# A change to a kernel

A Trainium2 kernel in Tile for eight cores. Each change is traced through the code before it is run; then its result is given, and at the end why.

## The inputs

From the reference program:

~~~python
D_MODEL = 1024
BATCH = 1
SEQ = 1024
DEPTH = 2
POOL_WINDOWS = (2, 4, 8, 16)
POOL_GROUP = D_MODEL // 8
POOL_WIDTH = POOL_GROUP * len(POOL_WINDOWS)
SSM_D_INNER = D_MODEL
SSM_HEAD_DIM = 64
SSM_HEADS = SSM_D_INNER // SSM_HEAD_DIM
SSM_GROUPS = 2
SSM_STATE = 128
SSM_CONV = 4
SSM_CHUNK = 128
SSM_CONV_DIM = SSM_D_INNER + 2 * SSM_GROUPS * SSM_STATE
EVEN_IN = POOL_WIDTH + SSM_D_INNER + SSM_CONV_DIM + SSM_HEADS
EVEN_MIX = POOL_WIDTH + SSM_D_INNER
FOX_HEADS = 8
FOX_HEAD_DIM = 64
FOX_WIDTH = FOX_HEADS * FOX_HEAD_DIM
MLA_HEADS = 8
MLA_NOPE = 64
MLA_ROPE = 32
MLA_V = 64
MLA_Q_RANK = 512
MLA_KV_RANK = 256
ROPE_THETA = 10000.0
ODD_IN = 3 * FOX_WIDTH + FOX_HEADS + MLA_Q_RANK + MLA_KV_RANK + MLA_ROPE
ODD_MIX = FOX_WIDTH + MLA_HEADS * MLA_V
ATTN_BLOCK = 128
D_FF = -(-8 * D_MODEL // (3 * 256)) * 256
DEEPNORM_ALPHA = (2 * DEPTH) ** 0.25
DEEPNORM_BETA = (8 * DEPTH) ** -0.25
N_EVEN = (DEPTH + 1) // 2
N_ODD = DEPTH // 2
LN_EPS = 1e-5
RMS_EPS = 1e-6
~~~

The reference program's inputs, by name, type and shape, before any split over the cores:

~~~text
x: bfloat16 [1, 1024, 1024]
even_w_in: bfloat16 [1, 1024, 3088]
pool_w: bfloat16 [1, 4, 128, 128]
pool_scale: bfloat16 [1, 512]
conv_w: bfloat16 [1, 4, 1536]
conv_b: bfloat16 [1, 1536]
dt_bias: bfloat16 [1, 16]
a_log: bfloat16 [1, 16]
d_skip: bfloat16 [1, 16]
ssm_norm_w: bfloat16 [1, 1024]
even_w_out: bfloat16 [1, 1536, 1024]
odd_w_in: bfloat16 [1, 1024, 2344]
fgate_b: bfloat16 [1, 8]
q_norm_w: bfloat16 [1, 512]
w_uq: bfloat16 [1, 512, 768]
kv_norm_w: bfloat16 [1, 256]
w_ukv: bfloat16 [1, 256, 1024]
odd_w_out: bfloat16 [1, 1024, 1024]
ffn_w_gate: bfloat16 [2, 1024, 2816]
ffn_w_up: bfloat16 [2, 1024, 2816]
ffn_w_down: bfloat16 [2, 2816, 1024]
ln_mix_g: bfloat16 [2, 1024]
ln_mix_b: bfloat16 [2, 1024]
ln_ffn_g: bfloat16 [2, 1024]
ln_ffn_b: bfloat16 [2, 1024]
~~~

## The kernel

This version passes the check below. Parts that the changes do not touch are left out, as marked.

~~~python
from contextlib import ExitStack
import numpy as np
import ml_dtypes
import concourse.bass as bass
from concourse import mybir
from concourse.replica_groups import PhysicalAddress, get_dma_mask_from_physical, logical_to_physical_core_id
BF = mybir.dt.bfloat16
H = mybir.dt.float16
F32 = mybir.dt.float32
ACT = mybir.ActivationFunctionType
OP = mybir.AluOpType
AX = mybir.AxisListType
ALPHA = float((2 * 2) ** 0.25)
G8 = [list(range(8))]
LN_EPS = 1e-5
RMS_EPS = 1e-6
BIG = -1.0e30
INFLIGHT = 3
NLOC = 6
def input_shard_spec():
    return {}
def _consts():
# ... lines 23 to 39 left out
    for first in range(2):
        for g, w in enumerate((2, 4, 8, 16)):
            for t in range(128):
                cnt = min(t + 1, w) if first == 0 else w
                for s in range(t - w + 1, t + 1):
                    if s >= 0:
# ... lines 46 to 52 left out
    ang = np.arange(1024, dtype=np.float32)[:, None] * freqs[None, :]
    c["rope"] = np.concatenate([np.cos(ang), np.sin(ang)], axis=1).astype(np.float32)
    return c
def kernel(tc, ins, outs):
    nc = tc.nc
# ... lines 58 to 61 left out
    V, S, P, PE = nc.vector, nc.scalar, nc.gpsimd, nc.tensor
    with (
        tc.sbuf_pool(name="cp", bufs=1) as cp,
        tc.sbuf_pool(name="wp", bufs=18) as wp,
        tc.sbuf_pool(name="cm", bufs=1) as cm,
# ... lines 67 to 69 left out
    ):
        xbig = cm.tile([128, 8192], H, name="xbig")
        hr = [cm.tile([128, 8, 128], H, name="hr%d" % j) for j in range(2)]
        yo = cm.tile([128, 8, 128], H, name="yo")
        rdt = cm.tile([128, 8, 4], F32, name="rdt")
        rlf = cm.tile([128, 8, 1], F32, name="rlf")
# ... lines 76 to 84 left out
        def exchange(*parts, mode="rearrange"):
            done = []
            for d, s_, pat in parts:
                sem = free_sems.pop(0)
                done.append((sem, cc.remote_dma_broadcast_einops(d, s_, remote_sem=sem, **{mode: pat}), d))
            trig = cc.triggers[-1]
            for sem, n, d in done:
                cc.wait_inc(sem, n, acquire=[d])
            return trig
        sb_even = tc.sbuf_pool(name="even", bufs=1)
        sb = sb_even.__enter__()
        def bank(shape=(128, 512), dt=F32, p=ppa):
            return p.tile(list(shape), dt, name="bank", tag="bank")
        def bankb(shape=(128, 512), dt=F32):
            return bank(shape, dt, ppb)
        wdma = []
        gate = []
        def hold(inst, skip=0):
            gate[:] = [[inst, skip]]
        def wdep(inst):
            if len(wdma) >= INFLIGHT:
                tc.add_manual_dep(inst.ins, wdma[-INFLIGHT].ins.name,
                                  mybir.DependencyInfo(mybir.DependencyClass.Sync, mybir.DependencyReason.DATA),
                                  reason="bounded weight stream")
            if gate and gate[0][1] > 0:
                gate[0][1] -= 1
            elif gate:
                tc.add_manual_dep(inst.ins, gate.pop(0)[0].ins.name,
                                  mybir.DependencyInfo(mybir.DependencyClass.Sync, mybir.DependencyReason.DATA),
                                  reason="weight stream held behind an exchange")
            wdma.append(inst)
        def after_w(inst):
            tc.add_manual_dep(inst.ins, wdma[-2].ins.name,
                              mybir.DependencyInfo(mybir.DependencyClass.Sync, mybir.DependencyReason.DATA),
                              reason="behind the weight stream")
        def load_w(src, rows, c0, c1, r0=0, eng=None):
            n = c1 - c0 if isinstance(c0, int) else 256
            cols = slice(c0, c1) if isinstance(c0, int) else bass.ds(c0, n)
            t = wp.tile([128, rows, n], BF, name="w", tag="w")
            wdep((eng or nc.sync).dma_start(out=t[:], in_=src[r0 * 128:(r0 + rows) * 128, cols].rearrange("(k p) n -> p k n", p=128)))
            return t
        S.preload_act_table_set("natural_log_exp_and_others")
        W = ins["even_w_in"][0]
        w_c = load_w(W, 8, 2816, 3088, eng=nc.scalar)
        pk_ = cp.tile([128, 4, 128], BF, name="pk_")
        nc.scalar.dma_start(out=pk_[:], in_=dr["pk"][:, :].rearrange("p (a b) -> p a b", a=4))
        ident, trib, maskA, maskB = (pk_[:, j, :] for j in range(4))
        wj = cp.tile([128, 512], BF, name="wj")
        V.memset(wj[:], 0.0)
        vec = cp.tile([32, 128], BF, name="vec")
        vcw = cp.tile([48, 128], BF, name="vcw")
        nc.scalar.dma_start(out=vcw[:], in_=ins["conv_w"][0].rearrange("k (t p) -> (k t) p", p=128))
        cbr = cp.tile([1, 1536], BF, name="cbr")
        nc.scalar.dma_start(out=cbr[:], in_=ins["conv_b"][0:1, :])
        one_r = cp.tile([1, 128], BF, name="one_r")
        V.memset(one_r[:], 1.0)
        V.memset(vec[:], 0.0)
        mhalf = cp.tile([128, 1], F32, name="mhalf")
        V.memset(mhalf[:], -0.5)
        ones_b = cp.tile([128, 1], BF, name="ones_b")
        V.memset(ones_b[:], 1.0)
        ones_f = cp.tile([128, 128], F32, name="ones_f")
        V.memset(ones_f[:], 1.0)
        def warm(n):
            wb = bank()
            for _ in range(n):
                PE.matmul(wb[:], wj[:, 0:128], wj[:], start=True, stop=True)
        warm(10)
        ahl = sb.tile([128, 128], BF, name="ahl")
        nahl = sb.tile([128, 128], BF, name="nahl")
        sel = cp.tile([128, 16, 128], BF, name="sel")
        for t_ in (ahl, nahl, sel):
            V.memset(t_[32:64], 0.0)
            V.memset(t_[64:128], 0.0)
        identh = cp.tile([128, 128], H, name="identh")
        V.tensor_copy(out=identh[:], in_=ident)
        tri = cp.tile([128, 128], F32, name="tri")
        V.tensor_copy(out=tri[:], in_=trib)
        xo = sb.tile([128, 1024], BF, name="xo")
        xh = sb.tile([16, 1024], BF, name="xh")
        x = ins["x"]
        nc.sync.dma_start(out=xo[:], in_=x[0, bass.ds(pid * 128, 128), :])
        nc.sync.dma_start(out=xh[:], in_=x[0, bass.ds(((pid + 7) % 8) * 128 + 112, 16), :])
        band = cp.tile([128, 4, 128], BF, name="band")
        bandh = cp.tile([16, 516], BF, name="bandh")
        fst = nc.s_assert_within((pid + 7) >> 3, 0, 1)
        nc.sync.dma_start(out=band[:], in_=dr["band"][bass.ds(fst, 1), 0:128, 0:512].rearrange("o p (g t) -> (o p) g t", g=4))
        nc.sync.dma_start(out=bandh[:], in_=dr["band"][bass.ds(fst, 1), 128:144, :].rearrange("o p t -> (o p) t"))
        w_b = load_w(W, 8, 2560, 2816)
        w_x = [load_w(W, 8, 1536 + 256 * j, 1792 + 256 * j) for j in range(2)]
        dtb = cp.tile([128, 16], BF, name="dtb")
        P.dma_start(out=dtb[:], in_=ins["dt_bias"][0:1, :].broadcast_to([128, 16]))
        alg = cp.tile([128, 16], BF, name="alg")
        P.dma_start(out=alg[:], in_=ins["a_log"][0:1, :].broadcast_to([128, 16]))
        P.dma_start(out=sel[0:32], in_=dr["sel"][:, :].rearrange("p (a b) -> p a b", a=16))
        R_NW, R_PS, R_QN, R_KN = 0, 8, 12, 16
        def vrow(r, n, src):
            P.dma_start(out=vec[r:r + n, :], in_=src)
        vrow(R_NW, 8, ins["ssm_norm_w"].rearrange("o (a p) -> (o a) p", p=128))
        vrow(R_PS, 4, ins["pool_scale"].rearrange("o (a p) -> (o a) p", p=128))
        vrow(R_QN, 4, ins["q_norm_w"].rearrange("o (a p) -> (o a) p", p=128))
        vrow(R_KN, 2, ins["kv_norm_w"].rearrange("o (a p) -> (o a) p", p=128))
        xTh = sb.tile([128, 8, 132], BF, name="xTh")
        xT = xTh[:, :, 4:132]
        pb = bank([128, 8, 128], BF)
        for k in range(8):
            PE.transpose(pb[:, k, :], xo[:, k * 128:(k + 1) * 128], ident)
        pv_ = bankb([128, 48], BF)
        PE.transpose(pv_[:], vcw[:], pk_[0:48, 0, 0:48])
        ph = bankb([128, 8, 4])
        for k in range(8):
            PE.matmul(ph[:, k, :], xh[:, k * 128:(k + 1) * 128], bandh[:, 512:516], start=True, stop=True)
        colc = cp.tile([128, 48], F32, name="colc")
        V.tensor_copy(out=colc[:], in_=pv_[:])
        V.tensor_copy(out=xTh[:, 0:4, 4:132], in_=pb[:, 0:4, :])
        S.copy(out=xTh[:, 4:8, 4:132], in_=pb[:, 4:8, :])
        V.tensor_copy(out=xTh[:, :, 1:4], in_=ph[:, :, 0:3])
        diag = sb.tile([128, 48, 128], BF, name="diag")
        def build_diag(eng, tile):
            for tap in range(4):
                j = tap * 12 + tile
                if eng is S:
                    S.mul(diag[:, j, :], ident, colc[:, j:j + 1])
                else:
                    V.tensor_scalar(diag[:, j, :], ident, colc[:, j:j + 1], None, OP.mult)
        xp = sb.tile([128, 8, 4, 128], H, name="xp")
        def pool_x(k, eng):
            pq = bankb([128, 4, 128])
            PE.matmul(pq[:], xo[:, k * 128:k * 128 + 128], band[:], start=True, stop=False)
            PE.matmul(pq[:], xh[:, k * 128:k * 128 + 128], bandh[:, 0:512], start=False, stop=True)
            eng(out=xp[:, k, :, :], in_=pq[:])
        build_diag(V, 10)
        build_diag(V, 11)
        pool_x(0, S.copy)
        sxbc = [sb.tile([128, 8, 128], H, name="sxbc%d" % j) for j in range(3)]
        pdt = bankb([128, 16])
        for k in range(8):
            PE.matmul(pdt[:], xT[:, k, :], w_c[:, k, 256:272], start=(k == 0), stop=(k == 7))
        sdt = sb.tile([128, 8, 4], F32, name="sdt")
        zt = sb.tile([128, 16], F32, name="zt")
        V.tensor_add(zt[:], pdt[:], dtb[:])
        za = sb.tile([128, 16], F32, name="za")
        V.scalar_tensor_tensor(out=za[:], in0=zt[:], scalar=-1.0, in1=zt[:], op0=OP.mult, op1=OP.max)
        S.activation(za[:], za[:], ACT.Exp, scale=-1.0)
        S.activation(za[:], za[:], ACT.Ln, bias=1.0)
        ea = sb.tile([128, 16], F32, name="ea")
        S.activation(ea[:], alg[:], ACT.Exp)
        V.scalar_tensor_tensor(out=sdt[:, :, 0:2], in0=zt[:].rearrange("p (s e) -> p s e", e=2), scalar=0.0,
                               in1=za[:].rearrange("p (s e) -> p s e", e=2), op0=OP.max, op1=OP.add)
        sdt_done = V.scalar_tensor_tensor(out=sdt[:, :, 2:4], in0=sdt[:, :, 0:2], scalar=-1.0,
                               in1=ea[:].rearrange("p (s e) -> p s e", e=2), op0=OP.mult, op1=OP.mult)
        exchange((rdt[:], sdt[:], "R p S e -> S p R e"))
        hold(sdt_done, 1)
        w_x += [load_w(W, 8, 1536 + 256 * j, 1792 + 256 * j) for j in range(2, 4)]
        w_z = [load_w(W, 8, 512 + 256 * j, 768 + 256 * j) for j in range(3)]
        E = sb.tile([128, 8, 2, 128], BF, name="E")
        ELf = sb.tile([128, 8, 2], F32, name="ELf")
        L = sb.tile([128, 8, 2, 128], BF, name="L")
        def decay_E(q):
            pe_ = bank([128, 4, 128])
            for i in range(4):
                PE.matmul(pe_[:, i, :], sel[:, 4 * q + i, :], ahl[:], start=True, stop=True)
            S.activation(E[:, 2 * q:2 * q + 2, :, :].rearrange("p a b t -> p (a b) t"), pe_[:], ACT.Exp)
            S.activation(ELf[:, 2 * q:2 * q + 2, :].rearrange("p a b -> p (a b)"), pe_[:, :, 127], ACT.Exp)
        def decay_L(q):
            pl = bankb([128, 4, 128])
            PE.matmul(pl[:], ident, maskB.unsqueeze(1).broadcast_to([128, 4, 128]), start=True, stop=False)
            PE.matmul(pl[:], nahl[:], sel[:, 4 * q:4 * q + 4, :], start=False, stop=False)
            for i in range(4):
                PE.matmul(pl[:, i, :], sel[:, 4 * q + i, :], ahl[:], start=False, stop=(i == 3))
            S.activation(L[:, 2 * q:2 * q + 2, :, :].rearrange("p a b t -> p (a b) t"), pl[:], ACT.Exp)
        sin = [sb.tile([128, 2, 132], H, name="sin%d" % j) for j in range(6)]
        def proj(w, j, eng):
            pp = bank([128, 2, 132])
            for m in range(2):
                for k in range(8):
                    PE.matmul(pp[:, m, 1:132], w[:, k, m * 128:m * 128 + 128], xTh[:, k, 1:132], start=(k == 0), stop=(k == 7))
            eng(out=sin[j][:, :, 1:132], in_=pp[:, :, 1:132])
        def conv(j):
            pc = bankb([128, 2, 128])
            for m in range(2):
                t0 = 2 * j + m
                PE.matmul(pc[:, m, :], cbr[:, t0 * 128:t0 * 128 + 128], one_r[:], start=True, stop=False)
                for tap in range(4):
                    PE.matmul(pc[:, m, :], diag[:, tap * 12 + t0, :], sin[j][:, m, 1 + tap:129 + tap], start=False, stop=(tap == 3))
            if j < 4:
                return S.activation(sxbc[0][:, 2 * j:2 * j + 2, :], pc[:], ACT.Silu)
            for m in range(2):
                S.activation(sxbc[j - 3][:, 4 * m:4 * m + 4, :], pc[:, m:m + 1, :].broadcast_to([128, 4, 128]), ACT.Silu)
        proj(w_c, 5, V.tensor_copy)
        pool_x(1, S.copy)
        for t0 in (8, 9):
            build_diag(S, t0)
        for t0 in (0, 1):
            build_diag(V, t0)
        proj(w_b, 4, V.tensor_copy)
        conv(5)
        for t0 in (2, 3):
            build_diag(V, t0)
        proj(w_x[0], 0, V.tensor_copy)
        conv(4)
        for q in range(2):
            P.tensor_tensor(diag[:, q * 12 + 4:q * 12 + 8, :], ident.unsqueeze(1).broadcast_to([128, 4, 128]),
                            colc[:, q * 12 + 4:q * 12 + 8].unsqueeze(2).broadcast_to([128, 4, 128]), OP.mult)
        exchange(*[(cin[j], sxbc[j][:], "R p S t -> S p R t") for j in (1, 2)])
        for q in range(2, 4):
            P.tensor_tensor(diag[:, q * 12 + 4:q * 12 + 8, :], ident.unsqueeze(1).broadcast_to([128, 4, 128]),
                            colc[:, q * 12 + 4:q * 12 + 8].unsqueeze(2).broadcast_to([128, 4, 128]), OP.mult)
        proj(w_x[1], 1, V.tensor_copy)
        pac = bankb([128, 16])
        PE.matmul(pac[:], tri[:], rdt[:, :, 2:4], start=True, stop=True)
        ah2 = sb.tile([128, 2, 16], BF, name="ah2")
        V.tensor_copy(out=ah2[:, 0, :], in_=pac[:])
        V.tensor_tensor(ah2[:, 1, :], pac[:], ah2[:, 0, :], OP.subtract)
        conv(0)
        conv(1)
        pat = bankb([32, 128], BF)
        PE.transpose(pat[:], ah2[:].rearrange("p a b -> p (a b)"), ident)
        V.tensor_copy(out=ahl[0:32], in_=pat[:])
        V.tensor_scalar(nahl[0:32], pat[:], -1.0, None, OP.mult)
        proj(w_x[2], 2, V.tensor_copy)
        pool_x(2, V.tensor_copy)
        conv(2)
        proj(w_x[3], 3, V.tensor_copy)
        xs_done = conv(3)
        exchange((cin[0], sxbc[0][:], "R p S t -> S p R t"))
        hold(xs_done)
        for q in range(4):
            decay_L(q)
            if q < 3:
                pool_x(3 + q, V.tensor_copy)
        dtc = sb.tile([128, 16], F32, name="dtc")
        V.tensor_copy(out=dtc[:].rearrange("p (c h) -> p c h", h=2), in_=rdt[:, :, 0:2])
        dd = sb.tile([128, 16], F32, name="dd")
        V.tensor_tensor(dd[:].unsqueeze(2), dtc[:].unsqueeze(2), L[:].rearrange("p c h t -> p (c h) t")[:, :, 127:128], OP.mult)
        dsk = cp.tile([128, 1], BF, name="dsk")
        for h in range(2):
            after_w(nc.sync.dma_start(out=dsk[64 * h:64 * h + 64, :],
                              in_=ins["d_skip"][0:1, bass.ds(pid * 2 + h, 1)].broadcast_to([64, 1])))
        w_z += [load_w(W, 8, 512 + 256 * j, 768 + 256 * j) for j in range(3, 4)]
        w_u = [load_w(W, 4, 0, 512, 4 * j) for j in range(2)]
        poolw = cp.tile([128, 4, 128], BF, name="poolw")
        after_w(nc.sync.dma_start(out=poolw[:], in_=ins["pool_w"][0].rearrange("g c d -> c g d")))
        wo = [load_w(ins["even_w_out"][0], 2, 0, 1024, 2 * j) for j in range(6)]
        rope = cp.tile([128, 32], F32, name="rope")
        after_w(nc.sync.dma_start(out=rope[:], in_=dr["rope"][bass.ds(pid * 128, 128), :]))
        def load_gb(g_row, b_row):
            rows = []
            for nm_, src_row in (("gb", g_row), ("bb", b_row)):
                t = cm.tile([128, 1024], H, name=nm_, tag="bcr", bufs=2)
                P.dma_start(out=t[:], in_=src_row.broadcast_to([128, 1024]))
                rows.append(t)
            return rows
        gb0 = load_gb(ins["ln_mix_g"][0:1, :], ins["ln_mix_b"][0:1, :])
        xs = xbig[:, 0:1024]
        xs3, Bm3, Cm3 = cin
        dskf = cp.tile([128, 1], F32, name="dskf")
        V.tensor_copy(out=dskf[:], in_=dsk[:])
        Bt = sb.tile([128, 8, 128], BF, name="Bt", tag="sxbc1")
        xdt = diag[:, 32:40, :].rearrange("p c (h d) -> p c h d", h=2)
        xdd = sb.tile([128, 8, 2, 64], BF, name="xdd", tag="sxbc2")
        xsT = diag[:, 40:48, :]
        cbm = sb.tile([128, 8, 128], BF, name="cbm")
        M = diag[:, 0:16, :].rearrange("p (c h) t -> p c h t", h=2)
        Ce = diag[:, 16:32, :].rearrange("p (c h) t -> p c h t", h=2)
        for q in range(2):
            pcb = bank([128, 4, 128])
            for i in range(4):
                c = 4 * q + i
                PE.matmul(pcb[:, i, :], Bm3[:, c, :], Cm3[:, c, :], start=True, stop=True)
            S.copy(out=cbm[:, 4 * q:4 * q + 4, :], in_=pcb[:])
        for q in range(2):
            decay_E(q)
# ... lines 358 to 360 left out
        V.tensor_copy(out=Bt[:], in_=pt[:])
# ... lines 362 to 364 left out
        for q in range(2):
            V.tensor_tensor(xdd[:, 4 * q:4 * q + 4].rearrange("p c h d -> p (c h) d"), pt2[:, 4 * q:4 * q + 4, :].rearrange("p c (h d) -> p (c h) d", h=2),
                            dd[:, 8 * q:8 * q + 8].unsqueeze(2).broadcast_to([128, 8, 64]), OP.mult)
        for q in range(2, 4):
            decay_E(q)
        P.tensor_tensor(Ce[:, :, 1, :], Cm3, E[:, :, 1, :], OP.mult)
        S.copy(out=xsT, in_=pt2[:])
        P.tensor_tensor(xdt.rearrange("p c h d -> p (c h) d"), xsT.rearrange("p c (h d) -> p (c h) d", h=2),
                        dtc[:].unsqueeze(2).broadcast_to([128, 16, 64]), OP.mult)
        def z_group(j):
            pz = bankb([128, 4, 128])
            for m in range(4):
                for k in range(8):
                    PE.matmul(pz[:, m, :], w_z[2 * j + m // 2][:, k, (m % 2) * 128:(m % 2) * 128 + 128], xT[:, k, :], start=(k == 0), stop=(k == 7))
            return pz
        def silu_z(j, pz):
            S.activation(sz[:, 4 * j:4 * j + 4, :], pz[:], ACT.Silu)
        def mmul(q):
            s_ = slice(4 * q, 4 * q + 4)
            V.tensor_tensor(M[:, s_, :, :], L[:, s_, :, :], cbm[:, s_, :].unsqueeze(2).broadcast_to([128, 4, 2, 128]), OP.mult)
        sz = sb.tile([128, 8, 128], H, name="sz")
        szw = sb.tile([128, 8, 128], H, name="szw")
        hst = [sb.tile([128, 2, 64], F32, name="hst%d" % c) for c in range(8)]
        hb = [sb.tile([128, 2, 64], BF, name="hb%d" % c) for c in range(8)]
        psts = []
        def states(q):
            pst = bank([128, 4, 2, 64])
            for i in range(4 - q):
                c = 4 * q + i
                PE.matmul(pst[:, i, :, :], Bt[:, c, :], xdd[:, c, :, :], start=True, stop=True)
            psts.append(pst)
        def step(c):
            if c == 0:
                V.tensor_copy(out=hst[1][:], in_=psts[0][:, 0, :, :])
            else:
                for h in range(2):
                    V.scalar_tensor_tensor(out=hst[c + 1][:, h, :], in0=hst[c][:, h, :], scalar=ELf[:, c, h:h + 1],
                                           in1=psts[c // 4][:, c % 4, h, :], op0=OP.mult, op1=OP.add)
            S.copy(out=hb[c + 1][:], in_=hst[c + 1][:])
        ysrc = sb.tile([128, 8, 128], H, name="ysrc", tag="sxbc0")
        def y_out(q):
            py = bank([128, 4, 128])
            for i in range(4):
                c = 4 * q + i
                for h in range(2):
                    o = py[64 * h:64 * h + 64, i, :]
                    if c > 0:
                        PE.matmul(o, hb[c][:, h, :], Ce[:, c, h, :], start=True, stop=False)
                    PE.matmul(o, xdt[:, c, h, :], M[:, c, h, :], start=(c == 0), stop=True)
            return V.scalar_tensor_tensor(out=ysrc[:, 4 * q:4 * q + 4, :].rearrange("p a t -> p (a t)"),
                                   in0=xs[:, 512 * q:512 * q + 512], scalar=dskf[:, 0:1],
                                   in1=py[:].rearrange("p a t -> p (a t)"), op0=OP.mult, op1=OP.add)
        states(0)
        states(1)
        for k in (6, 7):
            pool_x(k, S.copy)
        step(0)
        V.tensor_tensor(Ce[:, :, 0, :], Cm3, E[:, :, 0, :], OP.mult)
        mmul(0)
        for c in (1, 2, 3):
            step(c)
        pz0 = z_group(0)
        mmul(1)
        pvb = bankb([128, 32], BF)
        PE.transpose(pvb[:], vec[:], pk_[0:32, 0, 0:32])
        col = cp.tile([128, 32], F32, name="col")
        for c in (4, 5):
            step(c)
        silu_z(0, pz0)
        step(6)
        y_out(0)
        y_done = y_out(1)
        pd = bankb([128, 4, 128])
        for g in range(4):
            for k in range(8):
                PE.matmul(pd[:, g, :], w_u[k // 4][:, k % 4, g * 128:g * 128 + 128], xp[:, k, g, :], start=(k == 0), stop=(k == 7))
        yr = yo
        exchange((yr[:], ysrc[:], "R p S t -> S p R t"))
        hold(y_done)
        V.tensor_copy(out=col[:], in_=pvb[:])
        dT = sb.tile([128, 4, 128], H, name="dT")
        S.copy(out=dT[:], in_=pd[:])
        pz1 = z_group(1)
        pyp = bankb([128, 4, 128])
        for g in range(4):
            PE.matmul(pyp[:, g, :], poolw[:, g, :], dT[:, g, :], start=True, stop=True)
        ypT = sb.tile([128, 4, 128], H, name="ypT")
        V.tensor_tensor(ypT[:], pyp[:], col[:, R_PS:R_PS + 4].unsqueeze(2).broadcast_to([128, 4, 128]), OP.mult)
        silu_z(1, pz1)
        for j in range(2):
            s_ = slice(4 * j, 4 * j + 4)
            P.tensor_tensor(szw[:, s_], sz[:, s_], col[:, R_NW + 4 * j:R_NW + 4 * j + 4].unsqueeze(2).broadcast_to([128, 4, 128]), OP.mult)
        base = cm.tile([128, 1024], F32, name="base", tag="xr", bufs=2)
        pms = []
        for hf in range(2):
            pm = bankb()
            for g in range(4):
                PE.matmul(pm[:], ypT[:, g, :], wo[g // 2][:, g % 2, hf * 512:hf * 512 + 512], start=(g == 0), stop=(g == 3))
            pms.append(pm)
        def rstd_of(dst, src, eps, scale=1.0):
            V.tensor_scalar(dst, src, scale, eps, OP.mult, OP.add)
            P.tensor_tensor(dst, dst, mhalf[:], OP.pow)
        def ln_stats(st):
            mv = cm.tile([128, 2], F32, name="mv", bufs=2)
            V.bn_aggr(out=mv[:], in_=st[:].rearrange("p a b -> p (a b)"))
            rs = cm.tile([128, 1], F32, name="rs", bufs=2)
            rstd_of(rs[:], mv[:, 1:2], LN_EPS)
            return mv, rs
        def layer_norm(r, st, gb, bb):
            pbs = [bank([128, 4, 128], F32) for _ in range(2)]
            for c in range(8):
                PE.matmul(pbs[c // 4][:, c % 4, :], bb[:, c * 128:c * 128 + 128], identh[:], start=(c % 4 == 0), stop=False)
            warm(8)
            mv, rs = ln_stats(st)
            rg = cm.tile([128, 1024], H, name="rg")
# ... lines 480 to 482 left out
            dg = cm.tile([128, 2, 128], H, name="dg")
            V.tensor_scalar(dg[:, 0, :], identh[:], rs[:, 0:1], None, OP.mult)
            nb = cm.tile([128, 1], F32, name="nb", bufs=2)
            V.scalar_tensor_tensor(out=nb[:], in0=mv[:, 0:1], scalar=-1.0, in1=rs[:], op0=OP.mult, op1=OP.mult)
            V.tensor_scalar(dg[:, 1, :], identh[:], nb[:, 0:1], None, OP.mult)
            xT = cm.tile([128, 8, 128], H, name="xT", tag="xT", bufs=2)
            for c in range(8):
                PE.matmul(pbs[c // 4][:, c % 4, :], rg[:, c * 128:c * 128 + 128], dg[:, 0, :], start=False, stop=False)
                PE.matmul(pbs[c // 4][:, c % 4, :], gb[:, c * 128:c * 128 + 128], dg[:, 1, :], start=False, stop=(c % 4 == 3))
            V.tensor_copy(out=xT[:, 0:4, :], in_=pbs[0][:])
            xt_done = S.copy(out=xT[:, 4:8, :], in_=pbs[1][:])
            n = cm.tile([128, 1024], H, name="n")
            S.activation(n[:], r[:], ACT.Identity, scale=rs[:, 0:1], bias=nb[:, 0:1])
            def residual():
                xr = cm.tile([128, 1024], F32, name="xr", tag="xr", bufs=2)
                P.tensor_tensor(xr[:], n[:], gb[:], OP.mult)
                P.tensor_tensor(xr[:], xr[:], bb[:], OP.add)
                return xr
            return (xT, xt_done), residual
        def final_norm(r, st, gb, bb):
            mv, rs = ln_stats(st)
            nb = cm.tile([128, 1], F32, name="nb", bufs=2)
            V.scalar_tensor_tensor(out=nb[:], in0=mv[:, 0:1], scalar=-1.0, in1=rs[:], op0=OP.mult, op1=OP.mult)
            y = cm.tile([128, 1024], BF, name="y", tag="xr", bufs=2)
            n = cm.tile([128, 1024], H, name="n")
            S.activation(n[:, 512:], r[:, 512:], ACT.Identity, scale=rs[:, 0:1], bias=nb[:, 0:1])
            V.tensor_scalar(n[:, 0:512], r[:, 0:512], rs[:, 0:1], nb[:, 0:1], OP.mult, OP.add)
            for hf in range(2):
                s_ = slice(512 * hf, 512 * hf + 512)
                V.tensor_tensor(n[:, s_], n[:, s_], gb[:, s_], OP.mult)
                V.tensor_tensor(y[:, s_], n[:, s_], bb[:, s_], OP.add)
            return y
        fgb = cp.tile([128, 8], BF, name="fgb")
        w_fl = cp.tile([128, 8, 8], BF, name="w_fl")
        def load_fl():
            P.dma_start(out=fgb[:], in_=ins["fgate_b"][0:1, :].broadcast_to([128, 8]))
            P.dma_start(out=w_fl[:], in_=ins["odd_w_in"][0][:, 1536:1544].rearrange("(k p) n -> p k n", p=128))
        def ffn(l, xT_, residual, early=(), wtp=None):
            xT, xt_done = xT_
            wgt, wup, wdn = ins["ffn_w_gate"][l], ins["ffn_w_up"][l], ins["ffn_w_down"][l]
            fp = tc.sbuf_pool(name="ffn%d" % l, bufs=1, reuse_waits="tile")
            fb = fp.__enter__()
            hs = [fb.tile([128, 8, 128], H, name="hs%d" % j) for j in range(2)]
            wl = list(early)
            wl += [(load_w(wgt, 8, 256 * j, 256 * j + 256), load_w(wup, 8, 256 * j, 256 * j + 256)) for j in range(len(wl), NLOC // 2)]
            off = pid * 256 + NLOC * 128
            wds = {0: load_w(wdn, 2, 0, 1024, 0)}
            exchange(*[(xa[j], xT[:, 4 * j:4 * j + 4, :], "R p k t -> S p R k t") for j in range(2)], mode="repeat")
            if wtp is None:
                hold(xt_done, 1)
                wtp = (load_w(wgt, 8, off, None), load_w(wup, 8, off, None))
            else:
                wds.update({f: load_w(wdn, 2, 0, 1024, f) for f in range(2, 6, 2)})
                hold(xt_done)
            wds.update({f: load_w(wdn, 2, 0, 1024, f) for f in range(2, 22, 2) if f not in wds})
            xr = residual()
            hT = cm.tile([128, NLOC, 128], H, name="hT")
            for j in range(NLOC // 2):
                wg, wu = wl[j]
                pg = bankb([128, 4, 128])
                for m in range(4):
                    w = wg if m < 2 else wu
                    for k in range(8):
                        PE.matmul(pg[:, m, :], w[:, k, (m % 2) * 128:(m % 2) * 128 + 128], xT[:, k, :], start=(k == 0), stop=(k == 7))
                sg = cm.tile([128, 512], H, name="sgt", bufs=2)
                sgv = sg[:, 0:256].rearrange("p (a t) -> p a t", a=2)
                S.activation(sgv, pg[:, 0:2, :], ACT.Silu)
                V.tensor_tensor(hT[:, 2 * j:2 * j + 2, :], sgv, pg[:, 2:4, :], OP.mult)
            pd = [bank(), bank()]
            def down(n_, f, lt, hf):
                PE.matmul(pd[hf][:], lt, wds[f - f % 2][:, f % 2, hf * 512:hf * 512 + 512], start=(n_ == 0), stop=(n_ == 21))
# ... lines 554 to 556 left out
            for m in range(2):
                for hf in range(2):
                    pg = [bank([128, 4, 128]), bankb([128, 4, 128])]
                    for k in range(8):
                        for i in range(2):
                            PE.matmul(pg[i][:], wtp[i][:, k, m * 128:m * 128 + 128], xa[k // 4][:, 4 * hf:4 * hf + 4, k % 4, :],
                                      start=(k == 0), stop=(k == 7))
                    sg = cm.tile([128, 512], H, name="sgt", bufs=2)
                    sgv = sg[:].rearrange("p (a t) -> p a t", a=4)
                    S.activation(sgv, pg[0][:], ACT.Silu)
                    V.tensor_tensor(hs[m][:, 4 * hf:4 * hf + 4, :], sgv, pg[1][:], OP.mult)
                exchange((hr[m][:], hs[m][:], "R p S t -> S p R t"))
            nxt = load_gb(ins["ln_ffn_g"][l:l + 1, :], ins["ln_ffn_b"][l:l + 1, :])
            if l == 0:
                load_fl()
# ... lines 572 to 581 left out
            fp.__exit__(None, None, None)
            return out_ + (nxt,)
        def resid(pd, xr, scale=None):
            r = cm.tile([128, 1024], H, name="r")
            st = cm.tile([128, 2, 6], F32, name="st", bufs=2)
            for hf in range(2):
                s_ = slice(hf * 512, hf * 512 + 512)
                if scale is None:
                    V.scalar_tensor_tensor(out=r[:, s_], in0=xr[:, s_], scalar=ALPHA, in1=pd[hf][:], op0=OP.mult, op1=OP.add)
                else:
                    V.scalar_tensor_tensor(out=r[:, s_], in0=pd[hf][:], scalar=scale, in1=xr[:, s_], op0=OP.mult, op1=OP.add)
                V.bn_stats(out=st[:, hf, :], in_=r[:, s_])
            return r, st
        y2 = sb.tile([128, 8, 128], H, name="y2")
        y1 = sb.tile([128, 8, 128], BF, name="y1")
# ... lines 597 to 610 left out
        rsn = sb.tile([128, 1], F32, name="rsn")
# ... lines 612 to 619 left out
        WO = ins["odd_w_in"][0]
        w_cq = [load_w(WO, 4, 1544, 2056, 4 * j) for j in range(2)]
        w_kv = [load_w(WO, 4, 2056, 2344, 4 * j) for j in range(2)]
        w_uq = [load_w(ins["w_uq"][0], 2, 0, 768, 2 * j) for j in range(2)]
        w_ukv = load_w(ins["w_ukv"][0], 2, 0, 1024)
        w_q = [load_w(WO, 4, 0, 512, 4 * j) for j in range(2)]
        w_k = [load_w(WO, 4, 512, 1024, 4 * j) for j in range(2)]
        w_v = [load_w(WO, 4, 1024, 1536, 4 * j) for j in range(2)]
        sfx = sb.tile([128, 8, 196], BF, name="sfx")
        sml = sb.tile([128, 8, 258], H, name="sml")
# ... lines 630 to 632 left out
        DT = (BF, H)
        qTs = [sb.tile([128, 1024], DT[h], name="qT%d" % h) for h in range(2)]
        kTs = [sb.tile([128, 1024], DT[h], name="kT%d" % h) for h in range(2)]
# ... lines 636 to 648 left out
        slf = sb.tile([128, 8, 1], F32, name="slf")
        fz = sb.tile([128, 8], F32, name="fz")
        V.tensor_add(fz[:], pkv[:, 288:296], fgb[:])
        fa = sb.tile([128, 8], F32, name="fa")
        V.scalar_tensor_tensor(out=fa[:], in0=fz[:], scalar=-1.0, in1=fz[:], op0=OP.mult, op1=OP.max)
        S.activation(fa[:], fa[:], ACT.Exp, scale=-1.0)
        S.activation(fa[:], fa[:], ACT.Ln, bias=1.0)
        V.scalar_tensor_tensor(out=slf[:, :, 0], in0=fz[:], scalar=0.0, in1=fa[:], op0=OP.min, op1=OP.subtract)
        exchange((rlf[:], slf[:], "R p S e -> S p R e"))
        krf = sb.tile([128, 32], F32, name="krf")
        V.tensor_copy(out=krf[:], in_=pkv[:, 256:288])
        junk = sb.tile([128, 512], BF, name="junk")
        ssq = sb.tile([128, 2], F32, name="ssq")
        S.activation(junk[:, 0:256], pkv[:, 0:256], ACT.Square, scale=float(256 ** -0.5), accum_out=ssq[:, 1:2])
        S.activation(junk[:], pcq[:], ACT.Square, scale=float(512 ** -0.5), accum_out=ssq[:, 0:1])
        rsq = sb.tile([128, 2], F32, name="rsq")
        V.tensor_scalar(rsq[:], ssq[:], RMS_EPS, None, OP.add)
        P.tensor_tensor(rsq[:], rsq[:], mhalf[:].broadcast_to([128, 2]), OP.pow)
        kt_ = sb.tile([128, 64], F32, name="kt_")
        kro = sb.tile([128, 1, 32], BF, name="kro")
# ... lines 669 to 673 left out
        V.tensor_tensor(kro[:, 0, 16:32], kt_[:, 32:48], kt_[:, 48:64], OP.add)
        P.tensor_copy(out=sml[:, :, 160:192], in_=kro[:].broadcast_to([128, 8, 32]))
        cqn = sb.tile([128, 768], H, name="cqn")
        V.tensor_scalar(cqn[:, 0:512], pcq[:], rsq[:, 0:1], float(96 ** -0.5), OP.mult, OP.mult)
        V.tensor_scalar(cqn[:, 512:768], pkv[:, 0:256], rsq[:, 1:2], None, OP.mult)
        cqT = sb.tile([128, 6, 128], H, name="cqT")
        for j, w in enumerate((w_q, w_k, w_v)):
            pq = bankb([128, 8, 64])
            for k in range(8):
                PE.matmul(pq[:], xT2[:, k, :], w[k // 4][:, k % 4, :], start=(k == 0), stop=(k == 7))
            if j == 0:
                S.mul(sfx[:, :, 0:64], pq[:], 0.125)
            elif j == 1:
                S.copy(out=sfx[:, :, 64:128], in_=pq[:])
                ptc = bank([128, 6, 128], H)
                for c in range(6):
                    PE.transpose(ptc[:, c, :], cqn[:, c * 128:(c + 1) * 128], identh[:])
                V.tensor_tensor(cqT[:], ptc[:], col[:, R_QN:R_QN + 6].unsqueeze(2).broadcast_to([128, 6, 128]), OP.mult)
            else:
                S.copy(out=sfx[:, :, 130:194], in_=pq[:])
        lfx = sb.tile([128, 8], F32, name="lfx")
        V.memset(lfx[:, 0:1], 0.0)
        for c in range(1, 8):
            V.tensor_add(lfx[:, c:c + 1], lfx[:, c - 1:c], rlf[:, c - 1, :])
        pf = bank([128, 8])
        PE.matmul(pf[:], tri[:], rlf[:].rearrange("p r e -> p (r e)"), start=True, stop=False)
        PE.matmul(pf[:], ones_f[:], lfx[:], start=False, stop=True)
        fhl = sb.tile([128, 8, 2], BF, name="fhl")
        V.tensor_scalar(fhl[:, :, 0], pf[:], -1.0, None, OP.mult)
        V.scalar_tensor_tensor(out=fhl[:, :, 1], in0=pf[:], scalar=-1.0, in1=fhl[:, :, 0], op0=OP.mult, op1=OP.subtract)
        exchange((rfx, sfx[:], "R p S e -> S p R e"))
        qrf = sb.tile([128, 8, 32], F32, name="qrf")
        for j in range(2):
            pq = bank([128, 4, 128])
            for k in range(2):
                PE.matmul(pq[:], cqT[:, 4 + k, :], w_ukv[:, k, 512 * j:512 * j + 512], start=(k == 0), stop=(k == 1))
            S.copy(out=sml[:, 4 * j:4 * j + 4, 96:160], in_=pq[:, :, 0:64])
            V.tensor_copy(out=sml[:, 4 * j:4 * j + 4, 192:256], in_=pq[:, :, 64:128])
        def uq(j):
            pq = bank([128, 4, 96])
            for k in range(4):
                PE.matmul(pq[:], cqT[:, k, :], w_uq[k // 2][:, k % 2, 384 * j:384 * j + 384], start=(k == 0), stop=(k == 3))
            V.tensor_copy(out=qrf[:, 4 * j:4 * j + 4, :], in_=pq[:, :, 64:96])
            S.copy(out=sml[:, 4 * j:4 * j + 4, 0:64], in_=pq[:, :, 0:64])
        uq(0)
        wout = []
        OW = ins["odd_w_out"][0]
        for j in range(4):
            t = wp.tile([128, 2, 1024], BF, name="w", tag="w")
# ... lines 723 to 726 left out
        osrc = sb.tile([128, 8, 128], H, name="osrc")
        SRC, IDN, KR, V0 = (rfx, rml), (ident, identh[:]), (66, 96), (130, 192)
        mx = [sb.tile([128, 8, 2], F32, name="mx%d" % h) for h in range(2)]
        nm = [sb.tile([128, 8], F32, name="nm%d" % h) for h in range(2)]
        nhl = [sb.tile([128, 8, 2], DT[h], name="nhl%d" % h) for h in range(2)]
        PTs = [[sb.tile([128, 4 + 4 * c, 512], BF, name="PT%d%d" % (h, c)) for c in range(2)] for h in range(2)]
        def load_heads(h):
            dk, src = (64, 96)[h], SRC[h]
            if h == 0:
                V.tensor_copy(out=rfx[:, :, 128:130], in_=fhl[:])
            pk, pq = bank([128, 8, 128], DT[h]), bank([128, 8, 128], DT[h])
            for c in range(8):
                PE.transpose(pk[0:KR[h], c, :], src[:, c, dk:dk + KR[h]], IDN[h])
            for c in range(8):
                PE.transpose(pq[0:dk, c, :], src[:, c, 0:dk], IDN[h])
            for c in range(0, 8, 4):
                S.copy(out=kTs[h][0:KR[h], c * 128:c * 128 + 512], in_=pk[0:KR[h], c:c + 4, :].rearrange("p c t -> p (c t)"))
                (V.tensor_copy if h == 0 else S.copy)(out=qTs[h][0:dk, c * 128:c * 128 + 512], in_=pq[0:dk, c:c + 4, :].rearrange("p c t -> p (c t)"))
        def pass1(h, i, c):
            n = min(512, (i + 1) * 128 - c * 512)
            p1 = bankb()
            dg = (c == i // 4)
            PE.matmul(p1[:, 0:n], qTs[h][0:KR[h], i * 128:i * 128 + 128], kTs[h][0:KR[h], c * 512:c * 512 + n], start=True, stop=not dg)
            if dg:
                PE.matmul(p1[:, n - 128:n], ident, maskA, start=False, stop=True)
            V.reduce_max(out=mx[h][:, i, c:c + 1], in_=p1[:, 0:n], axis=AX.X)
        def neg_max(h, c):
            s_ = slice(4 * c, 4 * c + 4)
            if c:
                V.tensor_tensor(mx[h][:, s_, 0], mx[h][:, s_, 0], mx[h][:, s_, 1], OP.max)
            V.tensor_scalar(nhl[h][:, s_, 0], mx[h][:, s_, 0], -1.0, None, OP.mult)
            V.scalar_tensor_tensor(out=nhl[h][:, s_, 1], in0=mx[h][:, s_, 0], scalar=-1.0, in1=nhl[h][:, s_, 0], op0=OP.mult, op1=OP.subtract)
        def aug(h, c):
            pm = bank([128, 4, 128], DT[h])
            for ii in range(4):
                PE.transpose(pm[96:98, ii, :], nhl[h][:, 4 * c + ii, :], IDN[h], tile_position=(0, 96))
            S.copy(out=qTs[h][96:98, 512 * c:512 * c + 512], in_=pm[96:98, :, :].rearrange("p c t -> p (c t)"))
        def pass2(h, c, j):
            qs = max(j * 128, c * 512)
            n = (c + 1) * 512 - qs
            dg = (j * 128 >= c * 512)
            p2 = bank()
            PE.matmul(p2[:, 0:n], kTs[h][0:98, j * 128:j * 128 + 128], qTs[h][0:98, qs:qs + n], start=True, stop=not dg)
            if dg:
                PE.matmul(p2[:, 0:128], ident, maskB, start=False, stop=True)
            S.activation(PTs[h][c][:, j, qs - 512 * c:512], p2[:, 0:n], ACT.Exp)
        def pv(h, c):
            po = bank([128, 4, 128])
            for ii in range(4):
                i = 4 * c + ii
                for j in range(i + 1):
                    PE.matmul(po[:, ii, 0:65], PTs[h][c][:, j, ii * 128:ii * 128 + 128], SRC[h][:, j, V0[h]:V0[h] + 65], start=(j == 0), stop=(j == i))
            return po
        def norm(h, c, po):
            rc = sb.tile([128, 4, 1], F32, name="rc", bufs=2)
            V.reciprocal(rc[:], po[:, :, 64:65])
            return V.tensor_tensor(osrc[:, 4 * c:4 * c + 4, 64 * h:64 * h + 64], po[:, :, 0:64], rc[:].broadcast_to([128, 4, 64]), OP.mult)
        late = [(i, c) for i in range(4, 8) for c in range(2)]
        load_heads(0)
        uq(1)
        for i in range(2):
            pass1(0, i, 0)
        cosb = rope[:, 0:16].unsqueeze(1).broadcast_to([128, 8, 16])
        sinb = rope[:, 16:32].unsqueeze(1).broadcast_to([128, 8, 16])
        rt = sb.tile([128, 8, 64], F32, name="rt")
# ... lines 792 to 850 left out
        oT = sb.tile([128, 8, 128], H, name="oT")
        for c in range(8):
            PE.transpose(po[:, c, :], orc[:, c, :], identh[:])
        V.tensor_copy(out=oT[:, 0:4, :], in_=po[:, 0:4, :])
        S.copy(out=oT[:, 4:8, :], in_=po[:, 4:8, :])
# ... lines 856 to 882 left out
~~~

## The check

Each version is built for the chip and then run in the instruction-level simulator with its race detector on. The run must end, and the outputs must be finite and agree with the reference within bounds. A version can fail by a data race, a semaphore race, a deadlock, NaN or inf, wrong values, a read of memory that it has not written, or a refusal by the build. The simulator fills memory that was never written with NaN and refuses most reads of bytes that still belong to an earlier tile. Tile gives a tile its slot at its first write; tiles of one tag take their slots in the order in which the code first writes them, while other ready work may be reordered; a deadlock over slots is found when the kernel is built. The race detector takes semaphore waits and drains, with what follows from them, as order. Queue order serves between TensorE's matmuls and transposes, except in the row-tile case below; on another engine it does not order a compute instruction's write after an earlier compute instruction's read, whatever the distance. It also counts as data races, when nothing orders them, two engines on one PSUM bank and 32-partition quadrant, reads included; two matmuls from different row tiles of one tiling mode into one bank and quadrant; and two Pool instructions in which different Q7 cores both read or both write the same 16 partitions, the cores being counted from each operand's start partition. A wait on an engine's compute instruction covers its earlier compute instructions. Most reads of SBUF or PSUM bytes last written under another tensor's name are refused, padding included.

## Change 1, to the kernel above

~~~diff
--- before.py
+++ after.py
@@ -132,13 +132,9 @@
         wj = cp.tile([128, 512], BF, name="wj")
         V.memset(wj[:], 0.0)
         vec = cp.tile([32, 128], BF, name="vec")
-        vcw = cp.tile([48, 128], BF, name="vcw")
-        nc.scalar.dma_start(out=vcw[:], in_=ins["conv_w"][0].rearrange("k (t p) -> (k t) p", p=128))
-        cbr = cp.tile([1, 1536], BF, name="cbr")
-        nc.scalar.dma_start(out=cbr[:], in_=ins["conv_b"][0:1, :])
-        one_r = cp.tile([1, 128], BF, name="one_r")
-        V.memset(one_r[:], 1.0)
-        V.memset(vec[:], 0.0)
+        vcw = cp.tile([60, 128], BF, name="vcw")
+        nc.scalar.dma_start(out=vcw[0:48], in_=ins["conv_w"][0].rearrange("k (t p) -> (k t) p", p=128))
+        nc.scalar.dma_start(out=vcw[48:60], in_=ins["conv_b"][0:1, :].rearrange("o (t p) -> (o t) p", p=128))
         mhalf = cp.tile([128, 1], F32, name="mhalf")
         V.memset(mhalf[:], -0.5)
         ones_b = cp.tile([128, 1], BF, name="ones_b")
@@ -189,12 +185,12 @@
         pb = bank([128, 8, 128], BF)
         for k in range(8):
             PE.transpose(pb[:, k, :], xo[:, k * 128:(k + 1) * 128], ident)
-        pv_ = bankb([128, 48], BF)
-        PE.transpose(pv_[:], vcw[:], pk_[0:48, 0, 0:48])
+        pv_ = bankb([128, 60], BF)
+        PE.transpose(pv_[:], vcw[:], pk_[0:60, 0, 0:60])
         ph = bankb([128, 8, 4])
         for k in range(8):
             PE.matmul(ph[:, k, :], xh[:, k * 128:(k + 1) * 128], bandh[:, 512:516], start=True, stop=True)
-        colc = cp.tile([128, 48], F32, name="colc")
+        colc = cp.tile([128, 60], F32, name="colc")
         V.tensor_copy(out=colc[:], in_=pv_[:])
         V.tensor_copy(out=xTh[:, 0:4, 4:132], in_=pb[:, 0:4, :])
         S.copy(out=xTh[:, 4:8, 4:132], in_=pb[:, 4:8, :])
@@ -236,7 +232,6 @@
         exchange((rdt[:], sdt[:], "R p S e -> S p R e"))
         hold(sdt_done, 1)
         w_x += [load_w(W, 8, 1536 + 256 * j, 1792 + 256 * j) for j in range(2, 4)]
-        w_z = [load_w(W, 8, 512 + 256 * j, 768 + 256 * j) for j in range(3)]
         E = sb.tile([128, 8, 2, 128], BF, name="E")
         ELf = sb.tile([128, 8, 2], F32, name="ELf")
         L = sb.tile([128, 8, 2, 128], BF, name="L")
@@ -264,15 +259,14 @@
             pc = bankb([128, 2, 128])
             for m in range(2):
                 t0 = 2 * j + m
-                PE.matmul(pc[:, m, :], cbr[:, t0 * 128:t0 * 128 + 128], one_r[:], start=True, stop=False)
                 for tap in range(4):
-                    PE.matmul(pc[:, m, :], diag[:, tap * 12 + t0, :], sin[j][:, m, 1 + tap:129 + tap], start=False, stop=(tap == 3))
-            if j < 4:
-                return S.activation(sxbc[0][:, 2 * j:2 * j + 2, :], pc[:], ACT.Silu)
+                    PE.matmul(pc[:, m, :], diag[:, tap * 12 + t0, :], sin[j][:, m, 1 + tap:129 + tap], start=(tap == 0), stop=(tap == 3))
             for m in range(2):
-                S.activation(sxbc[j - 3][:, 4 * m:4 * m + 4, :], pc[:, m:m + 1, :].broadcast_to([128, 4, 128]), ACT.Silu)
+                d = sxbc[0][:, 2 * j + m, :] if j < 4 else sxbc[j - 3][:, 4 * m:4 * m + 4, :]
+                i_ = pc[:, m, :] if j < 4 else pc[:, m:m + 1, :].broadcast_to([128, 4, 128])
+                done = S.activation(d, i_, ACT.Silu, bias=colc[:, 48 + 2 * j + m:49 + 2 * j + m])
+            return done
         proj(w_c, 5, V.tensor_copy)
-        pool_x(1, S.copy)
         for t0 in (8, 9):
             build_diag(S, t0)
         for t0 in (0, 1):
@@ -282,11 +276,13 @@
         for t0 in (2, 3):
             build_diag(V, t0)
         proj(w_x[0], 0, V.tensor_copy)
-        conv(4)
+        bc_done = conv(4)
         for q in range(2):
             P.tensor_tensor(diag[:, q * 12 + 4:q * 12 + 8, :], ident.unsqueeze(1).broadcast_to([128, 4, 128]),
                             colc[:, q * 12 + 4:q * 12 + 8].unsqueeze(2).broadcast_to([128, 4, 128]), OP.mult)
         exchange(*[(cin[j], sxbc[j][:], "R p S t -> S p R t") for j in (1, 2)])
+        hold(bc_done)
+        w_z = [load_w(W, 8, 512 + 256 * j, 768 + 256 * j) for j in range(3)]
         for q in range(2, 4):
             P.tensor_tensor(diag[:, q * 12 + 4:q * 12 + 8, :], ident.unsqueeze(1).broadcast_to([128, 4, 128]),
                             colc[:, q * 12 + 4:q * 12 + 8].unsqueeze(2).broadcast_to([128, 4, 128]), OP.mult)
@@ -303,7 +299,6 @@
         V.tensor_copy(out=ahl[0:32], in_=pat[:])
         V.tensor_scalar(nahl[0:32], pat[:], -1.0, None, OP.mult)
         proj(w_x[2], 2, V.tensor_copy)
-        pool_x(2, V.tensor_copy)
         conv(2)
         proj(w_x[3], 3, V.tensor_copy)
         xs_done = conv(3)
@@ -311,8 +306,7 @@
         hold(xs_done)
         for q in range(4):
             decay_L(q)
-            if q < 3:
-                pool_x(3 + q, V.tensor_copy)
+            pool_x(1 + q, V.tensor_copy)
         dtc = sb.tile([128, 16], F32, name="dtc")
         V.tensor_copy(out=dtc[:].rearrange("p (c h) -> p c h", h=2), in_=rdt[:, :, 0:2])
         dd = sb.tile([128, 16], F32, name="dd")
@@ -416,7 +410,7 @@
                                    in1=py[:].rearrange("p a t -> p (a t)"), op0=OP.mult, op1=OP.add)
         states(0)
         states(1)
-        for k in (6, 7):
+        for k in (5, 6, 7):
             pool_x(k, S.copy)
         step(0)
         V.tensor_tensor(Ce[:, :, 0, :], Cm3, E[:, :, 0, :], OP.mult)
~~~

### Trace

1. The hunks, in order.
 - Hunk 1: `vcw` grows from [48,128] to [60,128] and gets a second DMA, `conv_b`, into partitions 48 to 59. `cbr`, `one_r` and both of their writes go, and so does `V.memset(vec[:], 0.0)`. `vec` itself stays as [32,128] BF in `cp`.
 - Hunk 2: `pv_` becomes [128,60], its identity slice becomes `pk_[0:60, 0, 0:60]`, and `colc` becomes [128,60] F32.
 - Hunk 3: the three `w_z` loads leave the place after `hold(sdt_done, 1)` (tag `w`, 18 slots).
 - Hunk 4: `conv` drops the bias matmul, starts at tap 0, and runs one Silu per m with a `colc` bias. `pool_x(1)` leaves.
 - Hunk 5: `bc_done = conv(4)`, `hold(bc_done)`, and the `w_z` loads arrive.
 - Hunks 6 to 8: `pool_x(2)` leaves, the decay loop runs `pool_x(1 + q)`, and the later loop runs k = 5, 6, 7.

2. Bias rows. `conv_b[0:1,:]` has 1536 = 12 x 128 elements, so `"o (t p) -> (o t) p"` gives [12,128], matching `vcw[48:60]`. The two DMAs together write all 60 rows under the name `vcw`. The transpose takes [60,128] in and [128,60] out, and the identity slice is 60 by 60 from a fully loaded `pk_`. The bf16 output has 60 elements per partition, an even count from a bank start, so the pairing rule for 2-byte transposes in the Trainium skill's PSUM page is met. `colc` has 60 columns, and the `V.tensor_copy` fills all of them.

3. Bias index. `colc[:, 48 + 2*j + m:49 + 2*j + m]` gives column 48 at j=0, m=0; column 53 at j=2, m=1; column 59 at j=5, m=1. The last is inside 60. Column 48+t0 holds conv_b tile t0, and t0 = 2j+m is the same tile as the taps use. `diag` still reads `tap * 12 + t0`, at most 47. A [128,1] F32 SBUF bias is legal on ScalarE.

4. Does accumulation survive without the bias matmul? For m=0, tap 0 has `start=True`, taps 1 to 3 add, and tap 3 stops. Then m=1, tap 0 clears the bank's written bits, but m=0 is finished and its data stays, as the PSUM page says only bits are cleared. Each group runs to its end before the next starts, so no partial sum is lost. Both Silu reads come after the m loop of matmuls in the code, and Tile orders PE against ACT in one bank by its dependencies. Shapes: j<4 reads and writes [128,128]; j of 4 or 5 writes [128,4,128] from a broadcast. No shape differs.

5. The returned instruction. `done` is the m=1 activation, and a wait on an engine's compute instruction covers its earlier compute instructions, so m=0 is covered as well. `xs_done` and `bc_done` are both real instructions. The exchanges name whole `sxbc` tiles, so both writes are among their sources.

6. Can the moved loads lock? After `hold(sdt_done, 1)`, `w_x[2]` takes the skip and `w_x[3]` takes the gate, so the gate is empty at `hold(bc_done)`. `w_z[0]` then waits for conv(4), which needs `w_b`, `sin[4]`, `diag` and `colc`. All of those come from loads issued earlier, and none needs `w_z`. The in-flight bound makes `w_z[0]` also wait for `w_x[1]`, an earlier DMA. `hold(xs_done)` is consumed by `w_z[3]`, and conv(3) needs `w_x[3]` but not `w_z`. Slots: 1 `w_c`, 1 `w_b`, 4 `w_x`, 4 `w_z`, 2 `w_u` and 6 `wo` make 18, which equals `bufs=18`. There is no cycle.

7. Pool coverage. k=0 runs early; q=0..3 gives k=1, 2, 3, 4; then 5, 6, 7. All eight are written before `pd` reads `xp[:, k, g, :]`. Each `pq` bank is released by its own copy. `xo`, `xh`, `band` and `bandh` are not rewritten in the printed lines. This closes.

8. The removed `one_r` and `cbr`: every printed reader was in `conv`. Left-out lines cannot be judged here.

9. The removed `V.memset(vec[:], 0.0)`. Who writes `vec` now? The four `vrow` calls: `R_NW` rows 0 to 7, `R_PS` rows 8 to 11, `R_QN` rows 12 to 15, `R_KN` rows 16 and 17. That makes 18 rows of 32. The reader is `PE.transpose(pvb[:], vec[:], pk_[0:32, 0, 0:32])`, which takes all 32 rows. Is there another writer of rows 18 to 31? No printed line writes them. The gaps between the declaration and this read are lines 358 to 360 and 362 to 364, around the `pt` and `pt2` work, and nothing printed points to `vec` there. Rows 18 to 31 are therefore read without having been written.

10. Does it matter that the useful columns end early? `col` is read at `R_PS:R_PS + 4`, `R_NW` up to column 7, and `R_QN:R_QN + 6`, so up to column 17. The unused columns would be harmless in value, but the transpose still reads the unwritten rows of `vec`, and `V.tensor_copy(out=col[:], in_=pvb[:])` then reads all 32 columns. `vec` sits in `cp` with `bufs=1`, so nothing printed has filled its slot before. The memory is NaN-filled; if the identity product is formed as a matmul, NaN times zero would reach the useful columns too. The fault does not depend on schedule, since no order of the instructions supplies those 14 rows.

11. Weighing. The bias rewrite, the gates, the slots and the pool order close. The remaining fault is certain on every schedule: the transpose of `vec` reads partitions 18 to 31 that nothing writes. NaN in `pvb` and `col` would only be its consequence, so an unwritten-memory report is the first one expected, with a NaN report as the near alternative.

Verdict before the run: it reads memory that it has not written, or goes out of bounds (chance of passing: 4 in 100).

### Result

The version produced NaN or inf.

~~~text
concourse.bass_interp.WorkerFailure: Worker process crashed during simulation: 1 (exit code 1), 2 (exit code 1), 3 (exit code 1), 4 (exit code 1), 5 (exit code 1), 6 (exit code 1), 7 (exit code 1), 8 (exit code 1)
Worker 1 raised bass_rust.NonfiniteError: bank_738 has 1792 nan elements, 43.75%
(The other workers' errors are in this exception's `raised`, and on stderr.)
~~~

## Trying a fix

Step 9 names the fault: bank_738 has 1792 / 0.4375 = 4096 elements, the [128, 32] of `pvb`, and 1792 = 128 x 14, the unwritten rows 18 to 31 of `vec`. A repair must write those rows before the `vrow` loads; the dropped memset does so.

~~~diff
--- before.py
+++ after.py
@@ -133,4 +133,5 @@
         V.memset(wj[:], 0.0)
         vec = cp.tile([32, 128], BF, name="vec")
+        V.memset(vec[:], 0.0)
         vcw = cp.tile([60, 128], BF, name="vcw")
         nc.scalar.dma_start(out=vcw[0:48], in_=ins["conv_w"][0].rearrange("k (t p) -> (k t) p", p=128))
~~~

The memset fills all 32 rows, and Tile orders the four `vrow` DMAs after it because they overwrite its bytes, so `pvb` and `col` become finite. No tile or slot is added. The moved gate, the 60-row transpose and the Silu bias stay as changed; a race or value fault in later code that the stop hid is the remaining risk, and a small one. Chance of passing: 92 in 100.

The patched version passed the check.

The run confirms that defining the padding rows is enough for the check; the patched version was not run on a chip. The patch removes the read of unwritten rows and gives up nothing of the bias or weight-stream change. The try's "A repair must write those rows before the `vrow` loads" is false: limiting the transpose, its identity slice, `pvb` and the copy into `col` to 18 would also avoid reading them.

## Why change 1 failed

The check fills never-written memory with NaN, padding included, and a transpose reads every row of its operand. Before the change, `V.memset(vec[:], 0.0)` was the only printed write to the padding rows of `vec`. The printed reads of `col` stop at column 17 (`R_QN:R_QN + 6`).

On a chip, those rows would hold leftover bytes, and the printed code never uses their columns, so only the checker objects (not run).

The trace in hindsight. Step 9 decided it: the rows written by `vrow`, the 32-row transpose and the missing writer. The patched version, which only restores the memset, passed.

Step 11 is false in "an unwritten-memory report is the first one expected": the report is `NonfiniteError` on a bank, which it named only as the near alternative. The verdict before the run took the same wrong class, a read of unwritten memory, though it rightly expected a failure and the fault behind it was the right one. Step 10's conditional spread of NaN into "the useful columns too" is settled against it: a spread would have made more than 14 x 128 elements NaN.

The slot count of 18 in step 6, the bias columns 48 to 59 and the gates agree with the code, and the pass showed no second fault. Steps 7, 8 and 9 lean on printed lines only and say so, or name the gaps.

To carry over. When a cleanup deletes a memset beside the lines it means to remove, count the rows that the remaining writes cover against the rows that each later reader, such as this transpose, takes, padding included.
